# A change to a kernel

A Trainium2 kernel in Tile for eight cores. Each change is traced through the code before it is run; then its result is given, and at the end why.

## The inputs

From the reference program:

~~~python
D_MODEL = 1024
BATCH = 1
SEQ = 512
DEPTH = 2
HEAD_DIM = 64
EPS = 1e-6
N_BRANCH = 3
CONV_WIDTH = D_MODEL
CONV_KERNEL = 31
RET_HEADS = 4
RET_QK_DIM = D_MODEL // RET_HEADS
RET_V_DIM = 2 * RET_QK_DIM
RET_CHUNK = 128
RET_THETA = 10000.0
ATTN_HEADS = D_MODEL // HEAD_DIM
ATTN_KV_HEADS = 4
ATTN_WINDOW = 128
ATTN_BLOCK = 128
ROPE_THETA = 500000.0
ROPE_DIM = HEAD_DIM // 4
IN_SPLITS = (
    2 * CONV_WIDTH,
    CONV_WIDTH,
    RET_HEADS * RET_QK_DIM,
    RET_HEADS * RET_QK_DIM,
    RET_HEADS * RET_V_DIM,
    RET_HEADS * RET_V_DIM,
    ATTN_HEADS * HEAD_DIM,
    ATTN_KV_HEADS * HEAD_DIM,
    ATTN_KV_HEADS * HEAD_DIM,
    ATTN_HEADS * HEAD_DIM,
    N_BRANCH * D_MODEL,
)
IN_WIDTH = sum(IN_SPLITS)
kernel_name = 'hybrid_conv_retention_swa_encoder'
_drawn_inputs = setup_float32
def setup_float32(seed: int = 0) -> dict:
    key = jax.random.key(0)
    ks = jax.random.split(key, 18)
    nrm = jax.random.normal
    f32 = jnp.float32
    ret_base = jnp.log(-jnp.log1p(-(2.0 ** (-5.0 - jnp.arange(RET_HEADS, dtype=f32)))))
    return {
        'x': nrm(ks[0], (BATCH, SEQ, D_MODEL), f32),
        'norm_g': 1.0 + 0.02 * nrm(ks[1], (DEPTH, D_MODEL), f32),
        'w_in': nrm(ks[2], (DEPTH, D_MODEL, IN_WIDTH), f32) * D_MODEL ** -0.5,
        'b_gate': 0.1 * nrm(ks[3], (DEPTH, N_BRANCH * D_MODEL), f32),
        'conv_dw': nrm(ks[4], (DEPTH, CONV_KERNEL, CONV_WIDTH), f32) * CONV_KERNEL ** -0.5,
        'conv_b': 0.02 * nrm(ks[5], (DEPTH, CONV_WIDTH), f32),
        'conv_ln_g': 1.0 + 0.02 * nrm(ks[6], (DEPTH, CONV_WIDTH), f32),
        'conv_ln_b': 0.02 * nrm(ks[7], (DEPTH, CONV_WIDTH), f32),
        'ret_decay': ret_base + 0.05 * nrm(ks[8], (DEPTH, 2, RET_HEADS), f32),
        'q_norm_g': 1.0 + 0.02 * nrm(ks[9], (DEPTH, HEAD_DIM), f32),
        'k_norm_g': 1.0 + 0.02 * nrm(ks[10], (DEPTH, HEAD_DIM), f32),
        'attn_sink': 0.5 * nrm(ks[11], (DEPTH, ATTN_HEADS), f32),
        'w_conv_out': nrm(ks[12], (DEPTH, CONV_WIDTH, D_MODEL), f32) * CONV_WIDTH ** -0.5,
        'w_ret_out': nrm(ks[13], (DEPTH, RET_HEADS * RET_V_DIM, D_MODEL), f32) * (RET_HEADS * RET_V_DIM) ** -0.5,
        'w_attn_out': nrm(ks[14], (DEPTH, ATTN_HEADS * HEAD_DIM, D_MODEL), f32) * (ATTN_HEADS * HEAD_DIM) ** -0.5,
        'w_out': nrm(ks[15], (DEPTH, D_MODEL, D_MODEL), f32) * D_MODEL ** -0.5,
    }
def setup_float32(seed=0):
    import zlib
    import numpy as np
    out = dict(_drawn_inputs(seed))
    spreads = {}
    factors = {'b_gate': 2.757,
     'conv_b': 5.323,
     'conv_ln_g': 8.0,
     'conv_ln_b': 8.0,
     'q_norm_g': 8.0,
     'k_norm_g': 8.0,
     'attn_sink': 8.0}
    for name, (base, spread) in spreads.items():
        noise = np.random.default_rng([zlib.crc32(name.encode()), seed]).standard_normal(out[name].shape)
        drawn = base * np.exp(spread * noise) if base else spread * noise
        out[name] = __import__('jax').numpy.asarray(drawn.astype(out[name].dtype))
    for name, factor in factors.items():
        out[name] = (out[name] * factor).astype(out[name].dtype)
    return out
def setup_inputs():
    return {k: jnp.asarray(v).astype(jnp.bfloat16) for k, v in setup_float32(0).items()}
~~~

## The kernel

This version passes the check below. Parts that the changes do not touch are left out, as marked.

~~~python
import numpy as np
import ml_dtypes
from concourse import mybir
import concourse.bass as bass
A = mybir.AluOpType
AF = mybir.ActivationFunctionType
AX = mybir.AxisListType
BF = mybir.dt.bfloat16
F32 = mybir.dt.float32
EPS = 1e-6
OFF = dict(a=0, b=1024, cg=2048, rq=3072, rk=4096, rv=5120, rg=7168, aq=9216, ak=10240, av=10496, ag=10752, gl=11776)
def input_shard_spec():
    return {}
def _consts():
    bf = ml_dtypes.bfloat16
    ident = np.eye(128, dtype=np.float32)
    pos = np.arange(512, dtype=np.float32)
    inv = (10000.0 ** (-np.arange(128, dtype=np.float32) / 128)).astype(np.float32)
    ang = inv[:, None] * pos[None, :]
    rcos, rsin = np.cos(ang), np.sin(ang)
    inv8 = (500000.0 ** (-np.arange(8, dtype=np.float32) / 8)).astype(np.float32)
    a8 = (pos[:, None] * inv8[None, :]).reshape(4, 128, 8).transpose(1, 0, 2)
    c8, s8 = np.cos(a8), np.sin(a8)
    arope = np.concatenate([c8, c8, -s8, s8], axis=2)
    i = np.arange(128)[:, None]
    j = np.arange(384)[None, :]
    mask = np.where((j >= i) & (j <= i + 256), 0.0, -1e30).astype(np.float32)
    w = np.zeros((8, 8, 4), np.float32)
# ... lines 29 to 35 stand in the diff
    out = outs[0]
# ... lines 37 to 43 stand in the diff
            inc = cc.remote_dma_broadcast_einops(dst, src, remote_sem=recv, **pat)
            cc.wait_inc(recv, inc, acquire=[dst])
    with tc.sbuf_pool(name="const", bufs=1) as cp, tc.sbuf_pool(name="wgt", bufs=1) as wp, \
            tc.sbuf_pool(name="act", bufs=1) as ap, tc.sbuf_pool(name="tmp", bufs=2) as tp, \
            tc.psum_pool(name="mm", bufs=5) as mm, tc.psum_pool(name="tr", bufs=3) as tr:
        xt = ap.tile([128, 4, 1024], BF, name="xt", tag="call")
        for rb in range(4):
            nc.sync.dma_start(out=xt[:, rb, :], in_=ins["x"][0, rb * 128:(rb + 1) * 128, :])
# ... lines 52 to 159 stand in the diff
        for rb in range(4):
            sq = tp.tile([128, 1024], BF, name="sq", tag="sq")
            nc.scalar.activation(out=sq[:], in_=xt[:, rb, :], func=AF.Square, accum_out=ss0[:, rb:rb + 1])
            ms = tp.tile([128, 1], F32, name="ms")
            nc.vector.tensor_scalar(out=ms[:], in0=ss0[:, rb:rb + 1], scalar1=1.0 / 1024, scalar2=EPS, op0=A.mult, op1=A.add)
            rsqrt(rs0[:, rb:rb + 1], ms[:], 1)
            xs = tp.tile([128, 1024], BF, name="xs", tag="xs")
            nc.vector.tensor_scalar(out=xs[:], in0=xt[:, rb, :], scalar1=rs0[:, rb:rb + 1], scalar2=None, op0=A.mult)
            ps = tr.tile([128, 2, 512], BF, name="trp")
            psv = ps[:].rearrange("p a (b r) -> p (a b) r", b=4)
# ... lines 170 to 183 stand in the diff
            av = ap.tile([128, 4, 64], BF, name="av")
            for rb in range(4):
                ps = mm.tile([128, 512], F32, name="mmp")
                for k in range(8):
                    nc.tensor.matmul(ps[:], hT[:, k, rb * 128:(rb + 1) * 128], W["vqkv"][:, k, :], start=(k == 0), stop=(k == 7))
# ... lines 189 to 196 stand in the diff
                nc.scalar.copy(out=q[:, 0, :], in_=p1[:])
                nc.scalar.copy(out=q[:, 1, :], in_=p2[:])
                m1 = tp.tile([128, 2, 512], BF, name="m1", tag="sq")
                m2 = tp.tile([128, 2, 512], BF, name="m2", tag="xs")
                nc.vector.tensor_tensor(out=m1[:, 0, :], in0=q[:, 0, :], in1=rcs[:, 0, :], op=A.mult)
                nc.vector.tensor_tensor(out=m1[:, 1, :], in0=q[:, 1, :], in1=rcs[:, 0, :], op=A.mult)
                nc.vector.tensor_tensor(out=m2[:, 0, :], in0=q[:, 1, :], in1=rcs[:, 1, :], op=A.mult)
                nc.vector.tensor_tensor(out=m2[:, 1, :], in0=q[:, 0, :], in1=rcs[:, 1, :], op=A.mult)
                t = ap.tile([128, 2, 512], BF, name=n + "T")
# ... lines 206 to 219 stand in the diff
            nc.vector.tensor_reduce(out=sa[:], in_=sqk[:].rearrange("p b (h d) -> p (b h) d", d=64), op=A.add, axis=AX.X)
            nc.vector.tensor_scalar(out=sa[:], in0=sa[:], scalar1=1.0 / 64, scalar2=EPS, op0=A.mult, op1=A.add)
            ra = tp.tile([128, 12], F32, name="ra")
# ... lines 223 to 229 stand in the diff
            nc.vector.tensor_copy(out=qn4[:, :, 0:3, 16:64], in_=av4[:, :, :, 16:64])
            r1 = tp.tile([128, 4, 3, 16], F32, name="r1")
            r2 = tp.tile([128, 4, 3, 16], F32, name="r2")
            def rope(lo, hi):
                return arope[:, :, lo:hi].unsqueeze(2).to_broadcast([128, 4, 3, hi - lo])
            nc.vector.tensor_tensor(out=r1[:], in0=av4[:, :, :, 0:16], in1=rope(0, 16), op=A.mult)
            nc.vector.tensor_tensor(out=r2[:, :, :, 0:8], in0=av4[:, :, :, 8:16], in1=rope(16, 24), op=A.mult)
# ... lines 237 to 242 stand in the diff
                nc.tensor.transpose(tps[:, 1, rb * 128:(rb + 1) * 128], qn[:, rb, 128:256], ident[:])
# ... lines 244 to 269 stand in the diff
                for jb in range(4):
                    nc.tensor.matmul(ps[:, 0:256], sT[:, jb, rb * 128:(rb + 1) * 128], rv[:, jb, :], start=(jb == 0), stop=(jb == 3))
                nc.scalar.copy(out=ro[:, rb, :], in_=ps[:, 0:256])
                bs = tp.tile([128, 6], F32, name="bs")
                nc.vector.bn_stats(out=bs[:], in_=ps[:, 0:256])
# ... lines 275 to 307 stand in the diff
                    pt = tp.tile([128, 384], BF, name="pt")
                    nc.scalar.copy(out=pt[:, 0:n], in_=pps[:, 0, 0:n])
# ... lines 310 to 321 stand in the diff
            aall = ap.tile([128, 8, 512], BF, name="aall", tag="aall")
            exchange(aall[:], aact[:], "a", repeat="R p f -> S p R f")
            cgt = gate2(colproj(W["cg"]), "cgt")
            rgt = []
            for b2 in range(2):
                ps = mm.tile([128, 512], F32, name="mmp")
                for r in range(2):
                    rb = 2 * b2 + r
                    for k in range(8):
                        nc.tensor.matmul(ps[:, r * 256:(r + 1) * 256], hT[:, k, rb * 128:(rb + 1) * 128], W["rg"][:, k, :],
                                         start=(k == 0), stop=(k == 7))
                rgt.append(gate2(ps, f"rgt{b2}"))
            sv = sall[:].rearrange("p r (b s) -> p r b s", s=4)
            wv = wsel[:].unsqueeze(2).to_broadcast([128, 8, 4, 4])
# ... lines 336 to 338 left out
            nc.vector.tensor_reduce(out=mom[:], in_=t0[:].rearrange("p r b s -> p b s r"), op=A.add, axis=AX.X)
            sv2 = sall[:].rearrange("p r (b t s) -> p r (b t) s", t=2, s=2)
            mom2 = mom[:].rearrange("p b (t s) -> p (b t) s", s=2)
            dv = tp.tile([128, 8, 8], F32, name="cmb1")
            nc.vector.tensor_tensor(out=dv[:], in0=sv2[:, :, :, 0], in1=mom2[:, :, 0].unsqueeze(1).to_broadcast([128, 8, 8]), op=A.subtract)
            nc.vector.tensor_tensor(out=dv[:], in0=dv[:], in1=dv[:], op=A.mult)
            dw4 = dv[:].rearrange("p r (b t) -> p r b t", t=2)
            w2 = wsel[:].rearrange("p r (t s) -> p r t s", s=2)[:, :, :, 0].unsqueeze(2).to_broadcast([128, 8, 4, 2])
# ... lines 347 to 354 stand in the diff
            for rb in range(4):
                yn = tp.tile([128, 128], BF, name="yn")
# ... lines 357 to 369 stand in the diff
            for rb in range(4):
                rn = tp.tile([128, 256], BF, name="rn")
                nc.vector.tensor_scalar(out=rn[:], in0=ro[:, rb, :], scalar1=mom[:, rb, 2:3], scalar2=rstd[:, 2 * rb + 1:2 * rb + 2],
                                        op0=A.subtract, op1=A.mult)
                nc.vector.tensor_tensor(out=rn[:], in0=rn[:], in1=rgt[rb // 2][:, (rb % 2) * 256:(rb % 2) * 256 + 256], op=A.mult)
                for t in range(2):
                    nc.tensor.transpose(rps[:, t, rb * 128:(rb + 1) * 128], rn[:, t * 128:(t + 1) * 128], ident[:])
            ract = ap.tile([128, 2, 512], BF, name="ract")
            nc.scalar.copy(out=ract[:, 0, :], in_=rps[:, 0, :])
            nc.vector.tensor_copy(out=ract[:, 1, :], in_=rps[:, 1, :])
            rall = ap.tile([128, 8, 1024], BF, name="rall", tag="rall")
            exchange(rall[:], ract[:].rearrange("p t f -> p (t f)"), "r", repeat="R p f -> S p R f")
            gl = []
# ... lines 383 to 389 stand in the diff
                for k in range(kk):
                    nc.tensor.matmul(ps[:], w[:, k, :], src(k), start=(k == 0), stop=(k == kk - 1))
                m = tp.tile([128, 512], BF, name=name)
                nc.vector.scalar_tensor_tensor(out=m[:], in0=g[:], scalar=1.0, in1=ps[:], op0=A.add, op1=A.mult)
                return m
            ma = proj(W["attn"], lambda k: aall[:, k, :], 8, gl[2], "mga")
            mc = proj(W["conv"], lambda k: call[:, k, :], 8, gl[0], "mgc")
            nc.vector.tensor_tensor(out=ma[:], in0=ma[:], in1=mc[:], op=A.add)
            mr = proj(W["ret"], lambda k: rall[:, k // 2, (k % 2) * 512:(k % 2) * 512 + 512], 16, gl[1], "mgr")
            mg = ap.tile([128, 512], BF, name="mg")
            nc.vector.tensor_tensor(out=mg[:], in0=ma[:], in1=mr[:], op=A.add)
# ... lines 401 to 438 stand in the diff
~~~

## The check

Each version is built for the chip and then run in the instruction-level simulator with its race detector on. The run must end, and the outputs must be finite and agree with the reference within bounds. A version can fail by a data race, a semaphore race, a deadlock, NaN or inf, wrong values, a read of memory that it has not written, or a refusal by the build. The simulator fills memory that was never written with NaN and refuses most reads of bytes that still belong to an earlier tile. Tile gives a tile its slot at its first write; tiles of one tag take their slots in the order in which the code first writes them, while other ready work may be reordered; a deadlock over slots is found when the kernel is built. The race detector takes semaphore waits and drains, with what follows from them, as order. Queue order serves between TensorE's matmuls and transposes, except in the row-tile case below; on another engine it does not order a compute instruction's write after an earlier compute instruction's read, whatever the distance. It also counts as data races, when nothing orders them, two engines on one PSUM bank and 32-partition quadrant, reads included; two matmuls from different row tiles of one tiling mode into one bank and quadrant; and two Pool instructions in which different Q7 cores both read or both write the same 16 partitions, the cores being counted from each operand's start partition. A wait on an engine's compute instruction covers its earlier compute instructions. Most reads of SBUF or PSUM bytes last written under another tensor's name are refused, padding included.

## Change 1, to the kernel above

~~~diff
--- before.py
+++ after.py
@@ -29,7 +29,8 @@
     for p in range(8):
         w[p, :, 0:2] = 1.0 / 8
         w[p, 2 * (p // 2):2 * (p // 2) + 2, 2:4] = 0.5
-    return dict(ident=ident.astype(bf), rcs=np.stack([rcos, rsin], 1).astype(bf), arope=arope.astype(np.float32),
+    i32 = np.tile(np.eye(32, dtype=np.float32), (4, 1))
+    return dict(i32=i32.astype(bf), ident=ident.astype(bf), rcs=np.stack([rcos, rsin], 1).astype(bf), arope=arope.astype(np.float32),
                 mask=mask, wsel=w.reshape(8, 32))
 def kernel(tc, ins, outs):
     nc = tc.nc
@@ -37,7 +38,10 @@
     G = [list(range(8))]
     C = {k: nc.inline_tensor(v, name="tbl_" + k) for k, v in _consts().items()}
     pid = nc.sync.partition_id()
-    half = nc.s_assert_within(pid >> 1, 0, 3)
+    half = nc.s_assert_within(pid >> 1, 0, 3, skip_runtime_bounds_check_because="partition_id is in range(8)")
+    pidg = nc.gpsimd.partition_id()
+    halfg = nc.s_assert_within(pidg >> 1, 0, 3, skip_runtime_bounds_check_because="partition_id is in range(8)")
+    pida = nc.scalar.partition_id()
     def exchange(dst, src, tag, **pat):
         with tc.collective(replica_groups=G, shared_outs=[dst], sems=1, stream=tag) as cc:
             (recv,) = cc.sems
@@ -52,108 +56,84 @@
         ident = cp.tile([128, 128], BF, name="ident")
         nc.scalar.dma_start(out=ident[:], in_=C["ident"][:, :])
         V = cp.tile([96, 128], BF, name="V")
-        NV = 45
-        for l in range(2):
-            o = l * NV
-            nc.sync.dma_start(out=V[o:o + 8, :], in_=ins["norm_g"][l, :].rearrange("(k p) -> k p", p=128))
-            nc.sync.dma_start(out=V[o + 8:o + 39, :], in_=ins["conv_dw"][l, :, bass.ds(pid * 128, 128)])
-            nc.sync.dma_start(out=V[o + 39:o + 40, :], in_=ins["conv_b"][l:l + 1, bass.ds(pid * 128, 128)])
-            nc.sync.dma_start(out=V[o + 40:o + 41, :], in_=ins["conv_ln_g"][l:l + 1, bass.ds(pid * 128, 128)])
-            nc.sync.dma_start(out=V[o + 41:o + 42, :], in_=ins["conv_ln_b"][l:l + 1, bass.ds(pid * 128, 128)])
-            nc.sync.dma_start(out=V[o + 42:o + 45, :],
-                              in_=ins["b_gate"][l, :].rearrange("(b d) -> b d", b=3)[:, bass.ds(pid * 128, 128)])
-        def load_in(l):
+        own = bass.ds(pida * 128, 128)
+        nc.scalar.dma_start(out=V[0:16, :], in_=ins["norm_g"][:, :].rearrange("l (k p) -> (l k) p", p=128))
+        nc.scalar.dma_start(out=V[16:78, :], in_=ins["conv_dw"][:, :, :].rearrange("l k c -> (l k) c")[:, own])
+        nc.scalar.dma_start(out=V[78:80, :], in_=ins["conv_ln_g"][:, own])
+        nc.scalar.dma_start(out=V[80:82, :], in_=ins["conv_ln_b"][:, own])
+        nc.scalar.dma_start(out=V[82:88, :], in_=ins["b_gate"][:, :].rearrange("l (b d) -> (l b) d", b=3)[:, own])
+        LNG, LNB, BG = 78, 80, 82
+        def seg(l, dst, off, width, sel):
+            nc.sync.dma_start(out=dst, in_=ins["w_in"][l][:, bass.ds(sel * width + off, width)].rearrange("(k p) c -> p k c", p=128))
+        def load_early(l):
             W = {}
-            w = ins["w_in"][l]
-            def seg(dst, off, width, sel):
-                nc.sync.dma_start(out=dst, in_=w[:, bass.ds(sel * width + off, width)].rearrange("(k p) c -> p k c", p=128))
             W["vqkv"] = wp.tile([128, 8, 512], BF, name="w_vqkv")
-            seg(W["vqkv"][:, :, 0:256], OFF["rv"], 256, pid)
-            seg(W["vqkv"][:, :, 256:384], OFF["aq"], 128, pid)
-            seg(W["vqkv"][:, :, 384:448], OFF["ak"], 64, half)
-            seg(W["vqkv"][:, :, 448:512], OFF["av"], 64, half)
-            for n in ("rq", "rk"):
+            seg(l, W["vqkv"][:, :, 0:256], OFF["rv"], 256, pid)
+            seg(l, W["vqkv"][:, :, 256:384], OFF["aq"], 128, pid)
+            seg(l, W["vqkv"][:, :, 384:448], OFF["ak"], 64, half)
+            seg(l, W["vqkv"][:, :, 448:512], OFF["av"], 64, half)
+            for n in ("rk", "rq"):
                 W[n] = wp.tile([128, 8, 256], BF, name="w_" + n)
-                seg(W[n][:], OFF[n], 256, half)
+                seg(l, W[n][:], OFF[n], 256, half)
             for n in ("b", "a"):
                 W[n] = wp.tile([128, 8, 128], BF, name="w_" + n)
-                seg(W[n][:], OFF[n], 128, pid)
-            W["rg"] = wp.tile([128, 8, 256], BF, name="w_rg")
-            seg(W["rg"][:], OFF["rg"], 256, pid)
-            for n, o in (("ag", OFF["ag"]), ("cg", OFF["cg"]), ("gl0", OFF["gl"]), ("gl1", OFF["gl"] + 1024), ("gl2", OFF["gl"] + 2048)):
-                W[n] = wp.tile([128, 8, 128], BF, name="w_" + n)
-                seg(W[n][:], o, 128, pid)
+                seg(l, W[n][:], OFF[n], 128, pid)
             return W
-        def load_out(l, W):
+        def load_late(l, W, after=None):
+            def tile(shape, name):
+                t = wp.tile(shape, BF, name=name)
+                if after is not None:
+                    nc.vector.tensor_copy(out=t[0:1, 0, 0:1], in_=after[0:1, 0, 0:1])
+                return t
+            for n, o, wd in (("cg", OFF["cg"], 128), ("ag", OFF["ag"], 128), ("rg", OFF["rg"], 256), ("gl0", OFF["gl"], 128),
+                             ("gl1", OFF["gl"] + 1024, 128), ("gl2", OFF["gl"] + 2048, 128)):
+                W[n] = tile([128, 8, wd], "w_" + n)
+                seg(l, W[n][:], o, wd, pid)
             for n, k, kk in (("attn", "w_attn_out", 8), ("conv", "w_conv_out", 8), ("ret", "w_ret_out", 16)):
-                W[n] = wp.tile([128, kk, 128], BF, name="wo_" + n)
+                W[n] = tile([128, kk, 128], "wo_" + n)
                 nc.sync.dma_start(out=W[n][:], in_=ins[k][l, :, bass.ds(pid * 128, 128)].rearrange("(k p) c -> p k c", p=128))
-            W["out"] = wp.tile([128, 8, 1024], BF, name="wo_out")
+            W["out"] = tile([128, 8, 1024], "wo_out")
             nc.sync.dma_start(out=W["out"][:], in_=ins["w_out"][l].rearrange("(k p) c -> p k c", p=128))
-        W = load_in(0)
-        load_out(0, W)
+        W = load_early(0)
+        load_late(0, W)
+        rcs = cp.tile([128, 2, 512], BF, name="rcs")
+        nc.gpsimd.dma_start(out=rcs[:], in_=C["rcs"][:, :, :])
         arope = cp.tile([128, 4, 32], F32, name="arope")
-        nc.scalar.dma_start(out=arope[:], in_=C["arope"][:, :, :])
-        rcs = cp.tile([128, 2, 512], BF, name="rcs")
-        nc.scalar.dma_start(out=rcs[:], in_=C["rcs"][:, :, :])
+        nc.gpsimd.dma_start(out=arope[:], in_=C["arope"][:, :, :])
+        qkg = cp.tile([128, 2, 2, 64], BF, name="qkg")
+        nc.gpsimd.dma_start(out=qkg[:, :, 0, :], in_=ins["q_norm_g"][:, :].unsqueeze(0).to_broadcast([128, 2, 64]))
+        nc.gpsimd.dma_start(out=qkg[:, :, 1, :], in_=ins["k_norm_g"][:, :].unsqueeze(0).to_broadcast([128, 2, 64]))
+        rdec = cp.tile([128, 2, 2], BF, name="rdec")
+        nc.gpsimd.dma_start(out=rdec[:], in_=ins["ret_decay"][:, :, bass.ds(halfg, 1)].rearrange("l t o -> (l t) o").unsqueeze(0).to_broadcast([128, 4, 1]).rearrange("p (l t) o -> p l (t o)", l=2))
+        sinkb = cp.tile([128, 2, 2], BF, name="sinkb")
+        nc.gpsimd.dma_start(out=sinkb[:], in_=ins["attn_sink"][:, bass.ds(pidg * 2, 2)].unsqueeze(0).to_broadcast([128, 2, 2]))
+        i32 = cp.tile([128, 32], BF, name="i32")
+        nc.gpsimd.dma_start(out=i32[:], in_=C["i32"][:, :])
         mask = cp.tile([128, 384], F32, name="mask")
-        nc.scalar.dma_start(out=mask[:], in_=C["mask"][:, :])
+        nc.gpsimd.dma_start(out=mask[:], in_=C["mask"][:, :])
+        cbrow = cp.tile([128, 2, 128], BF, name="cbrow")
+        nc.gpsimd.dma_start(out=cbrow[:], in_=ins["conv_b"][:, bass.ds(pidg * 128, 128)].unsqueeze(0).to_broadcast([128, 2, 128]))
         wsel = cp.tile([128, 8, 4], F32, name="wsel")
-        nc.sync.dma_start(out=wsel[:].rearrange("p a b -> p (a b)"), in_=C["wsel"][bass.ds(pid, 1), :].to_broadcast([128, 32]))
-        qkg = cp.tile([128, 2, 192], BF, name="qkg")
-        rdec = cp.tile([128, 2, 2], BF, name="rdec")
-        sinkb = cp.tile([128, 2, 2], BF, name="sinkb")
-        for l in range(2):
-            for h in range(2):
-                nc.scalar.dma_start(out=qkg[:, l, 64 * h:64 * h + 64], in_=ins["q_norm_g"][l:l + 1, :].to_broadcast([128, 64]))
-                nc.sync.dma_start(out=rdec[:, l, h:h + 1], in_=ins["ret_decay"][l, h:h + 1, bass.ds(half, 1)].to_broadcast([128, 1]))
-            nc.scalar.dma_start(out=qkg[:, l, 128:192], in_=ins["k_norm_g"][l:l + 1, :].to_broadcast([128, 64]))
-            nc.sync.dma_start(out=sinkb[:, l, :], in_=ins["attn_sink"][l:l + 1, bass.ds(pid * 2, 2)].to_broadcast([128, 2]))
-        g1row = cp.tile([64, 1024], BF, name="g1row")
-        nc.scalar.dma_start(out=g1row[:], in_=ins["norm_g"][1:2, :].to_broadcast([64, 1024]))
-        xo = cp.tile([64, 1024], BF, name="xo")
-        nc.sync.dma_start(out=xo[:], in_=ins["x"][0, bass.ds(pid * 64, 64), :])
-        nhalf = cp.tile([128, 16], F32, name="nhalf")
-        nc.gpsimd.memset(nhalf[:], -0.5)
-        def rsqrt(dst, src, n, p=128):
-            nc.gpsimd.tensor_tensor(out=dst, in0=src, in1=nhalf[0:p, 0:n], op=A.pow)
+        nc.gpsimd.dma_start(out=wsel[:].rearrange("p a b -> p (a b)"), in_=C["wsel"][bass.ds(pidg, 1), :].to_broadcast([128, 32]))
+        xo = ap.tile([64, 1024], BF, name="xo", tag="xo")
+        nc.gpsimd.dma_start(out=xo[:], in_=ins["x"][0, bass.ds(pidg * 64, 64), :])
+        onesf = cp.tile([64, 128], F32, name="onesf")
+        nc.vector.memset(onesf[:], 1.0)
+        onesb = cp.tile([128, 1], BF, name="onesb")
+        nc.vector.memset(onesb[:], 1.0)
+        def rsqrt(y, x, n, p=128, pool=tp):
+            i = pool.tile([128, 16], mybir.dt.int32, name="rsi")
+            t = pool.tile([128, 16], F32, name="rst")
+            nc.vector.tensor_scalar(out=i[0:p, 0:n], in0=x.bitcast(mybir.dt.int32), scalar1=1, scalar2=None, op0=A.logical_shift_right)
+            nc.vector.tensor_scalar(out=y.bitcast(mybir.dt.int32), in0=i[0:p, 0:n], scalar1=-1.0, scalar2=float(0x5f3759df), op0=A.mult, op1=A.add)
+            for _ in range(3):
+                nc.vector.scalar_tensor_tensor(out=t[0:p, 0:n], in0=y, scalar=-0.5, in1=y, op0=A.mult, op1=A.mult)
+                nc.vector.tensor_tensor(out=t[0:p, 0:n], in0=t[0:p, 0:n], in1=x, op=A.mult)
+                nc.vector.scalar_tensor_tensor(out=y, in0=t[0:p, 0:n], scalar=1.5, in1=y, op0=A.add, op1=A.mult)
         vps = tr.tile([128, 2, 512], BF, name="trp")
-        nc.tensor.transpose(vps[:, 0, 0:90], V[0:90, :], ident[0:90, 0:90])
-        VT = cp.tile([128, 2, NV], F32, name="VT")
-        nc.vector.tensor_copy(out=VT[:].rearrange("p l v -> p (l v)"), in_=vps[:, 0, 0:90])
-        VH = cp.tile([128, 2, 5], F32, name="VH")
-        nc.vector.tensor_scalar(out=VH[:], in0=VT[:, :, 40:45], scalar1=0.5, scalar2=None, op0=A.mult)
-        dwb = cp.tile([128, 2, 31], BF, name="dwb")
-        nc.vector.tensor_scalar(out=dwb[:], in0=VT[:, :, 8:39], scalar1=0.5, scalar2=None, op0=A.mult)
-        qkgf = cp.tile([128, 2, 192], F32, name="qkgf")
-        nc.vector.tensor_copy(out=qkgf[:, :, 0:128], in_=qkg[:, :, 0:128])
-        nc.vector.tensor_scalar(out=qkgf[:, :, 128:192], in0=qkg[:, :, 128:192], scalar1=0.125, scalar2=None, op0=A.mult)
-        sinkf = cp.tile([128, 2, 2], F32, name="sinkf")
-        nc.vector.tensor_copy(out=sinkf[:], in_=sinkb[:])
-        rel = ap.tile([128, 896], F32, name="rel", tag="aall")
-        nc.gpsimd.iota(rel[:], pattern=[[1, 896]], base=-384, channel_multiplier=-1, allow_small_or_imprecise_dtypes=True)
-        lg = cp.tile([128, 2, 2], F32, name="lg")
-        nc.scalar.activation(out=lg[:], in_=rdec[:], func=AF.Exp)
-        nlgf = cp.tile([128, 2], F32, name="nlgf")
-        nc.vector.tensor_scalar(out=nlgf[:], in0=lg[:, :, 0], scalar1=-1.0, scalar2=None, op0=A.mult)
-        ln16 = cp.tile([128, 1], F32, name="ln16")
-        nc.vector.memset(ln16[:], -float(np.log(16.0)))
-        band = []
-        for l in range(2):
-            t1 = ap.tile([128, 896], F32, name="bt1", tag="rall")
-            t2 = ap.tile([128, 896], F32, name="bt2", tag="sT")
-            nc.vector.tensor_scalar(out=t1[:], in0=rel[:], scalar1=0.0, scalar2=nlgf[:, l:l + 1], op0=A.max, op1=A.mult)
-            nc.vector.tensor_scalar(out=t2[:], in0=rel[:], scalar1=0.0, scalar2=lg[:, l, 1:2], op0=A.min, op1=A.mult)
-            nc.vector.tensor_tensor(out=t1[:], in0=t1[:], in1=t2[:], op=A.add)
-            bnd = cp.tile([128, 896], F32, name=f"band{l}")
-            nc.scalar.activation(out=bnd[:], in_=t1[:], func=AF.Exp, bias=ln16[:])
-            band.append(bnd)
-        def make_diag(l):
-            d = cp.tile([128, 31, 128], BF, name="diag", tag="diag")
-            nc.gpsimd.tensor_tensor(out=d[:], in0=ident[:].unsqueeze(1).to_broadcast([128, 31, 128]),
-                                    in1=dwb[:, l, :].unsqueeze(2).to_broadcast([128, 31, 128]), op=A.mult)
-            return d
-        diag = make_diag(0)
+        nc.tensor.transpose(vps[:, 0, 0:88], V[0:88, :], ident[0:88, 0:88])
+        VT = cp.tile([128, 88], F32, name="VT")
+        nc.vector.tensor_copy(out=VT[:], in_=vps[:, 0, 0:88])
         hT = ap.tile([128, 8, 512], BF, name="hT", tag="hT")
         ss0 = cp.tile([128, 4], F32, name="ss0")
         rs0 = cp.tile([128, 4], F32, name="rs0")
@@ -170,14 +150,67 @@
             for k in range(8):
                 nc.tensor.transpose(psv[:, k, :], xs[:, k * 128:(k + 1) * 128], ident[:])
             nc.vector.tensor_tensor(out=hT[:, :, rb * 128:(rb + 1) * 128], in0=psv,
-                                    in1=VT[:, 0, 0:8].unsqueeze(2).to_broadcast([128, 8, 128]), op=A.mult)
-        xres = xo
+                                    in1=VT[:, 0:8].unsqueeze(2).to_broadcast([128, 8, 128]), op=A.mult)
+        def constants():
+            K = {}
+            K["VH"] = cp.tile([128, 10], F32, name="VH")
+            nc.vector.tensor_scalar(out=K["VH"][:], in0=VT[:, LNG:88], scalar1=0.5, scalar2=None, op0=A.mult)
+            K["qkgf"] = cp.tile([128, 2, 3, 64], F32, name="qkgf")
+            for h in range(2):
+                nc.vector.tensor_copy(out=K["qkgf"][:, :, h, :], in_=qkg[:, :, 0, :])
+            nc.vector.tensor_scalar(out=K["qkgf"][:, :, 2, :], in0=qkg[:, :, 1, :], scalar1=0.125, scalar2=None, op0=A.mult)
+            K["sinkf"] = cp.tile([128, 2, 2], F32, name="sinkf")
+            nc.vector.tensor_copy(out=K["sinkf"][:], in_=sinkb[:])
+            return K
+        def make_bands():
+            rel = ap.tile([128, 896], F32, name="rel", tag="aall")
+            nc.gpsimd.iota(rel[:], pattern=[[1, 896]], base=-384, channel_multiplier=-1, allow_small_or_imprecise_dtypes=True)
+            lg = cp.tile([128, 2, 2], F32, name="lg")
+            nc.scalar.activation(out=lg[:], in_=rdec[:], func=AF.Exp)
+            nlgf = cp.tile([128, 2], F32, name="nlgf")
+            nc.vector.tensor_scalar(out=nlgf[:], in0=lg[:, :, 0], scalar1=-1.0, scalar2=None, op0=A.mult)
+            ln16 = cp.tile([128, 1], F32, name="ln16")
+            nc.vector.memset(ln16[:], -float(np.log(16.0)))
+            bands = []
+            for l in range(2):
+                t1 = ap.tile([128, 896], F32, name="bt1", tag="rall")
+                t2 = ap.tile([128, 896], F32, name="bt2", tag="sT")
+                nc.gpsimd.tensor_scalar(out=t1[:], in0=rel[:], scalar1=0.0, scalar2=nlgf[:, l:l + 1], op0=A.max, op1=A.mult)
+                nc.gpsimd.tensor_scalar(out=t2[:], in0=rel[:], scalar1=0.0, scalar2=lg[:, l, 1:2], op0=A.min, op1=A.mult)
+                nc.gpsimd.tensor_tensor(out=t1[:], in0=t1[:], in1=t2[:], op=A.add)
+                bnd = cp.tile([128, 896], F32, name=f"band{l}")
+                nc.scalar.activation(out=bnd[:], in_=t1[:], func=AF.Exp, bias=ln16[:])
+                bands.append(bnd)
+            return bands
+        def make_taps():
+            E = cp.tile([128, 2, 40], BF, name="tapE")
+            nc.vector.memset(E[:], 0.0)
+            nc.vector.tensor_scalar(out=E[:, :, 4:35], in0=VT[:, 16:78].rearrange("p (l k) -> p l k", l=2), scalar1=0.5, scalar2=None, op0=A.mult)
+            P = cp.tile([128, 2, 4, 36], BF, name="tapP")
+            for g in range(4):
+                for j in range(4):
+                    nc.vector.tensor_copy(out=P[32 * j:32 * j + 32, :, g, :], in_=E[32 * g:32 * g + 32, :, j:j + 36])
+            Q = cp.tile([128, 2, 4, 9, 4], BF, name="tapQ")
+            Pv = P[:].rearrange("p l g (m s) -> p (l g) m s", s=4)
+            Qv = Q[:].rearrange("p l g m s -> p (l g) m s")
+            for s in range(4):
+                nc.vector.tensor_copy(out=Qv[:, :, :, s], in_=Pv[:, :, :, 3 - s])
+            return Q
+        def make_diag(l, Q):
+            D = cp.tile([128, 4, 9, 128], BF, name=f"diag{l}")
+            for g in range(4):
+                nc.gpsimd.tensor_tensor(out=D[:, g].rearrange("p m (s c) -> p (m s) c", c=32),
+                                        in0=Q[:, l, g].rearrange("p m s -> p (m s)").unsqueeze(2).to_broadcast([128, 36, 32]),
+                                        in1=i32[:].unsqueeze(1).to_broadcast([128, 36, 32]), op=A.mult)
+            return D
+        band, diag, K, xT = None, [], None, None
+        V4 = cp.tile([128, 4, 136], BF, name="V4")
+        nc.gpsimd.memset(V4[:], 0.0)
         for l in range(2):
             def colproj(w, c0=0):
                 ps = mm.tile([128, 512], F32, name="mmp")
                 for k in range(8):
-                    nc.tensor.matmul(ps[:], w[:, k, c0:c0 + 128], hT[:, k, :],
-                                     start=(k == 0), stop=(k == 7))
+                    nc.tensor.matmul(ps[:], w[:, k, c0:c0 + 128], hT[:, k, :], start=(k == 0), stop=(k == 7))
                 return ps
             rv = ap.tile([128, 4, 256], BF, name="rv")
             aqk = ap.tile([128, 4, 192], F32, name="aqk")
@@ -189,8 +222,11 @@
                 nc.scalar.copy(out=rv[:, rb, :], in_=ps[:, 0:256])
                 nc.vector.tensor_copy(out=aqk[:, rb, :], in_=ps[:, 256:448])
                 nc.scalar.copy(out=av[:, rb, :], in_=ps[:, 448:512])
+            if l == 0:
+                K = constants()
+                band = make_bands()
             rT = {}
-            for n in ("rq", "rk"):
+            for n in ("rk", "rq"):
                 p1 = colproj(W[n], 0)
                 p2 = colproj(W[n], 128)
                 q = tp.tile([128, 2, 512], BF, name="qraw")
@@ -206,14 +242,6 @@
                 nc.vector.tensor_tensor(out=t[:, 0, :], in0=m1[:, 0, :], in1=m2[:, 0, :], op=A.subtract)
                 nc.vector.tensor_tensor(out=t[:, 1, :], in0=m1[:, 1, :], in1=m2[:, 1, :], op=A.add)
                 rT[n] = t
-            pb = colproj(W["b"])
-            tb = tp.tile([128, 512], BF, name="tanh")
-            nc.scalar.activation(out=tb[:], in_=pb[:], func=AF.Tanh, scale=0.5)
-            pa = colproj(W["a"])
-            v = ap.tile([128, 544], BF, name="convv")
-            nc.gpsimd.memset(v[:, 0:15], 0.0)
-            nc.gpsimd.memset(v[:, 527:544], 0.0)
-            nc.vector.scalar_tensor_tensor(out=v[:, 15:527], in0=tb[:], scalar=1.0, in1=pa[:], op0=A.add, op1=A.mult)
             sqk = ap.tile([128, 4, 192], F32, name="sqk", tag="sT")
             nc.vector.tensor_tensor(out=sqk[:], in0=aqk[:], in1=aqk[:], op=A.mult)
             sa = tp.tile([128, 12], F32, name="sa")
@@ -223,7 +251,7 @@
             rsqrt(ra[:], sa[:], 12)
             nc.vector.tensor_tensor(out=aqk[:].rearrange("p b (h d) -> p (b h) d", d=64), in0=aqk[:].rearrange("p b (h d) -> p (b h) d", d=64),
                                     in1=ra[:].unsqueeze(2).to_broadcast([128, 12, 64]), op=A.mult)
-            nc.vector.tensor_tensor(out=aqk[:], in0=aqk[:], in1=qkgf[:, l, :].unsqueeze(1).to_broadcast([128, 4, 192]), op=A.mult)
+            nc.vector.tensor_tensor(out=aqk[:], in0=aqk[:], in1=K["qkgf"][:, l].rearrange("p h d -> p (h d)").unsqueeze(1).to_broadcast([128, 4, 192]), op=A.mult)
             qn = ap.tile([128, 4, 256], BF, name="qn")
             av4 = aqk[:].rearrange("p b (h d) -> p b h d", d=64)
             qn4 = qn[:].rearrange("p b (h d) -> p b h d", d=64)
@@ -237,6 +265,26 @@
             nc.vector.tensor_tensor(out=r2[:, :, :, 8:16], in0=av4[:, :, :, 0:8], in1=rope(24, 32), op=A.mult)
             nc.vector.tensor_tensor(out=qn4[:, :, 0:3, 0:16], in0=r1[:], in1=r2[:], op=A.add)
             nc.vector.tensor_copy(out=qn[:, :, 192:256], in_=qn[:, :, 128:192])
+            pb = colproj(W["b"])
+            tb = tp.tile([128, 512], BF, name="tanh")
+            nc.scalar.activation(out=tb[:], in_=pb[:], func=AF.Tanh, scale=0.5)
+            pa = colproj(W["a"])
+            vd = tp.tile([128, 4, 128], BF, name="vd")
+            nc.vector.scalar_tensor_tensor(out=vd[:].rearrange("p j t -> p t j"), in0=tb[:].rearrange("p (t j) -> p t j", j=4), scalar=1.0,
+                                           in1=pa[:].rearrange("p (t j) -> p t j", j=4), op0=A.add, op1=A.mult)
+            if l == 0:
+                Q = make_taps()
+                diag.append(make_diag(0, Q))
+            for g in range(4):
+                for j in range(4):
+                    eng = nc.vector if j % 2 else nc.gpsimd
+                    eng.tensor_copy(out=V4[32 * j:32 * j + 32, g, 4:132], in_=vd[32 * g:32 * g + 32, j, :])
+            sT = ap.tile([128, 4, 512], BF, name="sT", tag="sT")
+            for jb in range(4):
+                ps = mm.tile([128, 512], F32, name="mmp")
+                for t in range(2):
+                    nc.tensor.matmul(ps[:], rT["rk"][:, t, jb * 128:(jb + 1) * 128], rT["rq"][:, t, :], start=(t == 0), stop=(t == 1))
+                nc.vector.tensor_tensor(out=sT[:, jb, :], in0=ps[:], in1=band[l][:, 384 - jb * 128:896 - jb * 128], op=A.mult)
             tps = tr.tile([128, 2, 512], BF, name="trp")
             for rb in range(4):
                 nc.tensor.transpose(tps[:, 0, rb * 128:(rb + 1) * 128], qn[:, rb, 0:128], ident[:])
@@ -244,26 +292,22 @@
             qkT = ap.tile([128, 2, 512], BF, name="qkT")
             nc.scalar.copy(out=qkT[:], in_=tps[:])
             yps = mm.tile([128, 512], F32, name="mmp")
-            for k in range(31):
-                nc.tensor.matmul(yps[:], diag[:, k, :], v[:, k:k + 512], start=(k == 0), stop=(k == 30))
+            for g in range(4):
+                for m in range(9):
+                    nc.tensor.matmul(yps[:, g * 128:(g + 1) * 128], diag[l][:, g, m, :], V4[:, g, m:m + 128], start=(m == 0), stop=(m == 8))
             yb = tp.tile([128, 512], BF, name="yb")
-            nc.scalar.activation(out=yb[:], in_=yps[:], func=AF.Identity, bias=VT[:, l, 39:40])
+            nc.scalar.copy(out=yb[:], in_=yps[:])
             stat = ap.tile([128, 4, 4], F32, name="stat")
             ytp = tr.tile([128, 2, 512], BF, name="trp")
-            for rb in range(4):
-                nc.tensor.transpose(ytp[:, 0, rb * 128:(rb + 1) * 128], yb[:, rb * 128:(rb + 1) * 128], ident[:])
+            for g in range(4):
+                nc.tensor.transpose(ytp[:, 0, g * 128:(g + 1) * 128], yb[:, g * 128:(g + 1) * 128], ident[:])
             yr = ap.tile([128, 4, 128], BF, name="yr")
-            nc.scalar.copy(out=yr[:], in_=ytp[:, 0, :].rearrange("p (b c) -> p b c", b=4))
+            nc.vector.tensor_tensor(out=yr[:].rearrange("p s (g c) -> p g s c", g=4), in0=ytp[:, 0, :].rearrange("p (g s c) -> p g s c", g=4, s=4),
+                                    in1=cbrow[:, l, :].rearrange("p (g c) -> p g c", g=4).unsqueeze(2).to_broadcast([128, 4, 4, 32]), op=A.add)
             for rb in range(4):
                 bs = tp.tile([128, 6], F32, name="bs")
                 nc.vector.bn_stats(out=bs[:], in_=yr[:, rb, :])
                 nc.vector.bn_aggr(out=stat[:, rb, 0:2], in_=bs[:])
-            sT = ap.tile([128, 4, 512], BF, name="sT", tag="sT")
-            for jb in range(4):
-                ps = mm.tile([128, 512], F32, name="mmp")
-                for t in range(2):
-                    nc.tensor.matmul(ps[:], rT["rk"][:, t, jb * 128:(jb + 1) * 128], rT["rq"][:, t, :], start=(t == 0), stop=(t == 1))
-                nc.vector.tensor_tensor(out=sT[:, jb, :], in0=ps[:], in1=band[l][:, 384 - jb * 128:896 - jb * 128], op=A.mult)
             ro = ap.tile([128, 4, 256], BF, name="ro")
             for rb in range(4):
                 ps = mm.tile([128, 512], F32, name="mmp")
@@ -275,33 +319,44 @@
                 nc.vector.bn_aggr(out=stat[:, rb, 2:4], in_=bs[:])
             sall = ap.tile([128, 8, 16], F32, name="sall")
             exchange(sall[:], stat[:].rearrange("p b s -> p (b s)"), "st", repeat="R p f -> S p R f")
+            def gate2(ps, name):
+                t = tp.tile([128, 512], BF, name="tanh")
+                nc.scalar.activation(out=t[:], in_=ps[:], func=AF.Tanh, scale=0.5)
+                g = ap.tile([128, 512], BF, name=name)
+                nc.vector.scalar_tensor_tensor(out=g[:], in0=t[:], scalar=1.0, in1=ps[:], op0=A.add, op1=A.mult)
+                return g
             mx = tp.tile([128, 8], F32, name="mx")
             sm = tp.tile([128, 8], F32, name="sm")
             es = tp.tile([128, 8], F32, name="es")
+            rec = tp.tile([128, 8], F32, name="rec")
             nmx = tp.tile([128, 8], F32, name="nmx")
             oT = mm.tile([128, 512], F32, name="mmp")
-            pT = {}
             for h in range(2):
+                cs = slice(4 * h, 4 * h + 4)
+                pp, win = [], []
                 for nb in range(4):
                     c = h * 4 + nb
                     ks, ke = max(0, nb - 1) * 128, min(4, nb + 2) * 128
                     n, wo = ke - ks, ks - (nb - 1) * 128
+                    win.append((ks, n))
                     ps = mm.tile([128, 512], F32, name="mmp")
                     nc.tensor.matmul(ps[:, 0:n], qkT[64 * h:64 * h + 64, 0, nb * 128:(nb + 1) * 128], qkT[64 * h:64 * h + 64, 1, ks:ke],
                                      start=True, stop=True)
                     s = tp.tile([128, 384], F32, name="sc")
                     nc.vector.tensor_tensor_reduce(out=s[:, 0:n], in0=ps[:, 0:n], in1=mask[:, wo:wo + n], scale=1.0,
-                                                   scalar=sinkf[:, l, h:h + 1], op0=A.add, op1=A.max, accum_out=mx[:, c:c + 1])
+                                                   scalar=K["sinkf"][:, l, h:h + 1], op0=A.add, op1=A.max, accum_out=mx[:, c:c + 1])
                     nc.vector.tensor_scalar(out=nmx[:, c:c + 1], in0=mx[:, c:c + 1], scalar1=-1.0, scalar2=None, op0=A.mult)
-                    p = tp.tile([128, 384], BF, name="p")
+                    p = ap.tile([128, 384], BF, name=f"p{nb}")
                     nc.scalar.activation(out=p[:, 0:n], in_=s[:, 0:n], func=AF.Exp, bias=nmx[:, c:c + 1], accum_out=sm[:, c:c + 1])
-                    nc.scalar.activation(out=es[:, c:c + 1], in_=sinkf[:, l, h:h + 1], func=AF.Exp, bias=nmx[:, c:c + 1])
-                    den = tp.tile([128, 1], F32, name="den")
-                    nc.vector.tensor_tensor(out=den[:], in0=sm[:, c:c + 1], in1=es[:, c:c + 1], op=A.add)
-                    rec = tp.tile([128, 1], F32, name="rec")
-                    nc.vector.reciprocal(out=rec[:], in_=den[:])
+                    pp.append(p)
+                nc.scalar.activation(out=es[:, cs], in_=nmx[:, cs], func=AF.Exp, bias=K["sinkf"][:, l, h:h + 1])
+                nc.vector.tensor_tensor(out=sm[:, cs], in0=sm[:, cs], in1=es[:, cs], op=A.add)
+                nc.vector.reciprocal(out=rec[:, cs], in_=sm[:, cs])
+                for nb in range(4):
+                    c = h * 4 + nb
+                    ks, n = win[nb]
                     pn = tp.tile([128, 384], BF, name="pn")
-                    nc.vector.tensor_scalar(out=pn[:, 0:n], in0=p[:, 0:n], scalar1=rec[:], scalar2=None, op0=A.mult)
+                    nc.vector.tensor_scalar(out=pn[:, 0:n], in0=pp[nb][:, 0:n], scalar1=rec[:, c:c + 1], scalar2=None, op0=A.mult)
                     pps = tr.tile([128, 2, 512], BF, name="trp")
                     for kb in range(n // 128):
                         nc.tensor.transpose(pps[:, 0, kb * 128:(kb + 1) * 128], pn[:, kb * 128:(kb + 1) * 128], ident[:])
@@ -310,12 +365,6 @@
                     for kb in range(n // 128):
                         nc.tensor.matmul(oT[64 * h:64 * h + 64, nb * 128:(nb + 1) * 128], av[:, ks // 128 + kb, :], pt[:, kb * 128:(kb + 1) * 128],
                                          start=(kb == 0), stop=(kb == n // 128 - 1), skip_group_check=True)
-            def gate2(ps, name):
-                t = tp.tile([128, 512], BF, name="tanh")
-                nc.scalar.activation(out=t[:], in_=ps[:], func=AF.Tanh, scale=0.5)
-                g = ap.tile([128, 512], BF, name=name)
-                nc.vector.scalar_tensor_tensor(out=g[:], in0=t[:], scalar=1.0, in1=ps[:], op0=A.add, op1=A.mult)
-                return g
             agt = gate2(colproj(W["ag"]), "agt")
             aact = ap.tile([128, 512], BF, name="aact")
             nc.vector.tensor_tensor(out=aact[:], in0=oT[:], in1=agt[:], op=A.mult)
@@ -347,8 +396,7 @@
             nc.vector.tensor_tensor(out=dw4, in0=dw4, in1=w2, op=A.mult)
             vs = tp.tile([128, 8], F32, name="vs")
             nc.vector.tensor_reduce(out=vs[:], in_=dv[:].rearrange("p r c -> p c r"), op=A.add, axis=AX.X)
-            nc.vector.tensor_tensor(out=vs[:], in0=vs[:], in1=mom2[:, :, 1], op=A.add)
-            nc.vector.tensor_scalar(out=vs[:], in0=vs[:], scalar1=EPS, scalar2=None, op0=A.add)
+            nc.vector.scalar_tensor_tensor(out=vs[:], in0=vs[:], scalar=EPS, in1=mom2[:, :, 1], op0=A.add, op1=A.add)
             rstd = tp.tile([128, 8], F32, name="rstd")
             rsqrt(rstd[:], vs[:], 8)
             cps = tr.tile([128, 2, 512], BF, name="trp")
@@ -357,13 +405,15 @@
                 nc.vector.tensor_scalar(out=yn[:], in0=yr[:, rb, :], scalar1=mom[:, rb, 0:1], scalar2=rstd[:, 2 * rb:2 * rb + 1],
                                         op0=A.subtract, op1=A.mult)
                 nc.tensor.transpose(cps[:, 0, rb * 128:(rb + 1) * 128], yn[:], ident[:])
+            lng, lnb = K["VH"][:, l:l + 1], K["VH"][:, 2 + l:3 + l]
             ct = tp.tile([128, 512], BF, name="tanh")
-            nc.scalar.activation(out=ct[:], in_=cps[:, 0, :], func=AF.Tanh, scale=VH[:, l, 0:1], bias=VH[:, l, 1:2])
+            nc.scalar.activation(out=ct[:], in_=cps[:, 0, :], func=AF.Tanh, scale=lng, bias=lnb)
             cu = tp.tile([128, 512], BF, name="cu")
-            nc.vector.tensor_scalar(out=cu[:], in0=cps[:, 0, :], scalar1=VH[:, l, 0:1], scalar2=VH[:, l, 1:2], op0=A.mult, op1=A.add)
+            nc.vector.tensor_scalar(out=cu[:], in0=cps[:, 0, :], scalar1=lng, scalar2=lnb, op0=A.mult, op1=A.add)
             nc.vector.scalar_tensor_tensor(out=cu[:], in0=ct[:], scalar=1.0, in1=cu[:], op0=A.add, op1=A.mult)
             cact = ap.tile([128, 512], BF, name="cact")
-            nc.vector.tensor_tensor(out=cact[:], in0=cu[:], in1=cgt[:], op=A.mult)
+            nc.vector.tensor_tensor(out=cact[:].rearrange("p (t s) -> p s t", s=4), in0=cu[:].rearrange("p (s t) -> p s t", s=4),
+                                    in1=cgt[:].rearrange("p (t s) -> p s t", s=4), op=A.mult)
             call = ap.tile([128, 8, 512], BF, name="call", tag="call")
             exchange(call[:], cact[:], "c", repeat="R p f -> S p R f")
             rps = tr.tile([128, 2, 512], BF, name="trp")
@@ -383,7 +433,7 @@
             for b in range(3):
                 ps = colproj(W[f"gl{b}"])
                 t = ap.tile([128, 512], BF, name=f"gl{b}")
-                nc.scalar.activation(out=t[:], in_=ps[:], func=AF.Tanh, scale=0.5, bias=VH[:, l, 2 + b:3 + b])
+                nc.scalar.activation(out=t[:], in_=ps[:], func=AF.Tanh, scale=0.5, bias=K["VH"][:, 4 + 3 * l + b:5 + 3 * l + b])
                 gl.append(t)
             def proj(w, src, kk, g, name):
                 ps = mm.tile([128, 512], F32, name="mmp")
@@ -401,38 +451,52 @@
             mrow = ap.tile([128, 8, 64], BF, name="mrow")
             exchange(mrow[:], mg[:].rearrange("p (s f) -> p s f", s=8), "m", rearrange="R p S f -> S p R f")
             if l == 0:
-                Wn = load_in(1)
-                diag = make_diag(1)
-            ops = [mm.tile([128, 512], F32, name="mmp") for _ in range(2)]
-            for c in range(2):
+                Wn = load_early(1)
+                diag.append(make_diag(1, Q))
+                xps = tr.tile([128, 2, 512], BF, name="trp")
                 for k in range(8):
-                    nc.tensor.matmul(ops[c][0:64, :], mrow[:, k, :], W["out"][:, k, c * 512:(c + 1) * 512], start=(k == 0), stop=(k == 7))
-            xn = ap.tile([64, 1024], F32 if l == 0 else BF, name=f"xn{l}")
-            for c in range(2):
-                nc.vector.scalar_tensor_tensor(out=xn[:, c * 512:(c + 1) * 512], in0=ops[c][0:64, :], scalar=0.25,
-                                               in1=xres[:, c * 512:(c + 1) * 512], op0=A.mult, op1=A.add)
+                    nc.tensor.transpose(xps[:, 0, k * 64:(k + 1) * 64], xo[:, k * 128:(k + 1) * 128], ident[0:64, 0:64])
+                xT = ap.tile([128, 512], F32, name="xT0")
+                nc.scalar.copy(out=xT[:], in_=xps[:, 0, :])
+            ops = mm.tile([128, 512], F32, name="mmp")
+            for c in range(8):
+                for k in range(8):
+                    nc.tensor.matmul(ops[:, c * 64:(c + 1) * 64], W["out"][:, k, c * 128:(c + 1) * 128], mrow[:, k, :], start=(k == 0), stop=(k == 7))
             if l == 0:
-                load_out(1, Wn)
+                xn = ap.tile([128, 512], F32, name="xT1")
+                nc.vector.scalar_tensor_tensor(out=xn[:], in0=ops[:], scalar=0.25, in1=xT[:], op0=A.mult, op1=A.add)
+                sq = tp.tile([128, 512], BF, name="sqx")
+                nc.scalar.activation(out=sq[:], in_=xn[:], func=AF.Square)
+                xg = tp.tile([128, 8, 64], F32, name="xg", tag="xs")
+                nc.vector.tensor_tensor(out=xg[:], in0=xn[:].rearrange("p (k c) -> p k c", k=8), in1=VT[:, 8:16].unsqueeze(2).to_broadcast([128, 8, 64]), op=A.mult)
+                sps = mm.tile([128, 512], F32, name="mmp")
+                for k in range(8):
+                    nc.tensor.matmul(sps[0:64, 0:1], sq[:, k * 64:(k + 1) * 64], onesb[:], start=(k == 0), stop=(k == 7))
+                ms = tp.tile([64, 1], F32, name="ms1")
+                nc.vector.tensor_scalar(out=ms[:], in0=sps[0:64, 0:1], scalar1=1.0 / 1024, scalar2=EPS, op0=A.mult, op1=A.add)
+                rs = tp.tile([64, 1], F32, name="rs1")
+                rsqrt(rs[:], ms[:], 1, 64)
+                dg = tp.tile([64, 64], F32, name="dg")
+                nc.vector.tensor_scalar(out=dg[:], in0=ident[0:64, 0:64], scalar1=rs[:], scalar2=None, op0=A.mult)
+                bps = mm.tile([128, 512], F32, name="mmp")
+                nc.tensor.matmul(bps[:, 0:64], onesf[:], dg[:], start=True, stop=True)
+                hm = ap.tile([128, 8, 64], BF, name="hm")
+                nc.vector.tensor_tensor(out=hm[:], in0=xg[:], in1=bps[:, 0:64].unsqueeze(1).to_broadcast([128, 8, 64]), op=A.mult)
+                hT = ap.tile([128, 8, 512], BF, name="hT2", tag="hT")
+                exchange(hT[:], hm[:], "h", repeat="R p k c -> S p k (R c)")
                 W = Wn
-                ss = tp.tile([64, 1], F32, name="ss1")
-                sq = tp.tile([64, 1024], BF, name="sq", tag="sq")
-                nc.scalar.activation(out=sq[:], in_=xn[:], func=AF.Square, accum_out=ss[:])
-                nc.vector.tensor_scalar(out=ss[:], in0=ss[:], scalar1=1.0 / 1024, scalar2=EPS, op0=A.mult, op1=A.add)
-                rs = tp.tile([64, 1], F32, name="rs1")
-                rsqrt(rs[:], ss[:], 1, 64)
-                dg = tp.tile([64, 64], BF, name="dg")
-                nc.vector.tensor_scalar(out=dg[:], in0=ident[0:64, 0:64], scalar1=rs[:], scalar2=None, op0=A.mult)
-                xg = tp.tile([64, 1024], BF, name="xg", tag="xs")
-                nc.vector.tensor_tensor(out=xg[:], in0=xn[:], in1=g1row[:], op=A.mult)
-                hp = mm.tile([128, 512], F32, name="mmp")
+                load_late(1, W, after=hT)
+                xT = xn
+            else:
+                xb = tp.tile([128, 512], BF, name="xb")
+                nc.vector.scalar_tensor_tensor(out=xb[:], in0=ops[:], scalar=0.25, in1=xT[:], op0=A.mult, op1=A.add)
+                fps = tr.tile([128, 2, 512], BF, name="trp")
                 for k in range(8):
-                    nc.tensor.matmul(hp[:, k * 64:(k + 1) * 64], xg[:, k * 128:(k + 1) * 128], dg[:], start=True, stop=True, skip_group_check=True)
-                hm = ap.tile([128, 512], BF, name="hm")
-                nc.scalar.copy(out=hm[:], in_=hp[:])
-                hT = ap.tile([128, 8, 512], BF, name="hT2", tag="hT")
-                exchange(hT[:], hm[:].rearrange("p (k c) -> p k c", k=8), "h", repeat="R p k c -> S p k (R c)")
-                xres = xn
-            else:
-                fin = ap.tile([64, 8, 1024], BF, name="fin", tag="rall")
-                exchange(fin[:], xn[:], "f", repeat="R p f -> S p R f")
-                nc.sync.dma_start(out=out[0].rearrange("(r p) d -> p r d", p=64), in_=fin[:])
+                    nc.tensor.transpose(fps[0:64, k // 4, (k % 4) * 128:(k % 4 + 1) * 128], xb[:, k * 64:(k + 1) * 64], ident[:])
+                xf = ap.tile([64, 2, 512], BF, name="xf", tag="xo")
+                fin = ap.tile([64, 8, 2, 512], BF, name="fin", tag="rall")
+                ov = out[0].rearrange("(r p) (a d) -> p r a d", p=64, a=2)
+                for a in range(2):
+                    (nc.scalar.copy if a == 0 else nc.vector.tensor_copy)(out=xf[:, a, :], in_=fps[0:64, a, :])
+                    exchange(fin[:, :, a, :], xf[:, a, :], f"f{a}", repeat="R p f -> S p R f")
+                    (nc.sync if a == 0 else nc.scalar).dma_start(out=ov[:, :, a, :], in_=fin[:, :, a, :])
~~~

### Trace

1. The hunks, in order.
 - `_consts`: adds `i32`, four stacked 32x32 identities.
 - Header: adds `pidg`, `halfg`, `pida`.
 - Loads: `V` is packed to 88 rows; `load_in`/`load_out` become `load_early`/`load_late`; small tables move to the gpsimd queue; `xo` moves to pool `act`; `cbrow`, `onesf`, `onesb` and `i32` are new; `rsqrt` moves to VectorE.
 - Constants become helpers. `make_taps` adds `tapE`, `tapP`, `tapQ`; `make_diag` allocates `diag0` and `diag1`; `V4` is new.
 - Layer body: polyphase convolution through `V4`, `vd` and the new diag; `sT` moves up; the softmax denominator is batched with `p0` to `p3`; `cact` is re-interleaved.
 - Tail: the output projection is transposed, with `xT0`, `xT1`, `sqx`, `xb`, `xf` and a split `fin`.

2. Do the rows of `V` match their readers? `norm_g` fills rows 0 to 15, `conv_dw` 16 to 77, ln_g 78 to 79, ln_b 80 to 81, `b_gate` 82 to 87. The transpose reads `V[0:88, :]`, all written. `VH` takes VT columns 78 to 87: `l` is ln_g, `2 + l` is ln_b, and `4 + 3 * l + b` is the gate, at most 9 of 10 columns. The indices agree.

3. Is the new `rsqrt` legal and accurate? The shift goes to an int32 tile. Then `-1*i + 0x5f3759df` runs in VectorE's fp32, which the Trainium skill's VectorE page calls exact only below 2^24, so the guess loses low bits only. Three rounds of `y*(1.5 - 0.5*x*y*y)` remove that. The widest call has n = 12 of 16 columns.

4. Is the polyphase convolution aligned? `V4[32j+c, g, 4+u]` holds time 4u+j. The tap is `E[32g+c, j+4m+3-s]`, which is weight k = j+4m-1-s. Input time minus output time is 4(m-4)+j-s, and adding 15 gives the same k. First trip m=0, j=0, s=0: E column 3, a zero. Middle m=4, j=2, s=1: column 20, k=16. Last m=8, j=3, s=0: column 38 of 40, a zero. `V4[:, g, m:m+128]` ends at 136, the tile's width, with its borders cleared by `memset(V4[:], 0.0)`. The values agree.

5. Does the phase order survive to `cact`? Output partitions are (s, c). The transposes give `ytp[t, g, (s c)]`, and `yr[p, s, (g c)]` is position 4p+s. After normalisation, cps columns are (s t), and the last multiply writes `"p (t s) -> p s t"` with `cgt` viewed likewise. Natural order is restored before the exchange.

6. Do accumulation groups in one bank spoil each other? `yps` runs g=0 through all nine m before g=1; `ops` runs c=0 through eight k before c=1. A start clears the bank's bits, not its data, and earlier groups are complete by then. No open sum is lost.

7. Tag orders. `sT` is written as bt2, bt2, sqk, sT, sqk, sT, each after the earlier tile's last reader. `xo` is last read by the xps transposes in layer 0, long before `xf`. `load_late(1, ...)` writes one element from `hT` before each DMA; the old `out` weight is last read by the `ops` matmuls, which precede the `hT` exchange. No cycle appears.

8. Pool and partitions: `memset(V4[:], 0.0)` covers 128 partitions, and later Pool copies write `V4[64:96]` with cores counted from their own start. Different cores write those partitions, so completion must order them. The write-after-write goes through the same tile, and Tile tracks it and owns the semaphores. The printed lines show no hidden aliasing that would defeat that.

9. Softmax: `es = exp(nmx + sink)` with `bias=K["sinkf"][:, l, h:h+1]` equals the old expression. `rec[:, cs]` is written before `rec[:, c:c+1]` is read, and the four p tiles stay live under distinct names.

10. Space. `diag` grew from one 7936-byte slot to two of 4*9*128*2 = 9216, and other tiles were added, so the total is formed in bytes per partition.
 - `wgt`: 8192 + 2*4096 + 2*2048 (b, a) + 2*2048 (cg, ag) + 4096 (rg) + 3*2048 + 2*2048 + 4096 + 16384 = 59392, unchanged.
 - `const`: diag 18432, bands 7168, rcs 2048, mask 1536, qkgf 1536, V4 1088, taps 1312, the rest about 3456; about 36576.
 - `act`: call, hT and aall 24576, rall 16384, sT 4096, xo 2048, giving 47104. The others: rv 2048, aqk 3072, av 512, rqT and rkT 4096, qn 2048, qkT 2048, stat 64, yr 1024, ro 2048, sall 512, p0 to p3 3072, four gates 4096, aact and cact 2048, ract 2048, gl 3072, mg and mrow 2048, xT0 and xT1 4096, hm 1024; 38976. Together 86080.

11. `tmp` has two slots per tag. One set: sq, xs, qraw 6144; r1, r2 1536; tanh, vd, yb 3072; sc 1536; pn, pt 1536; cu 1024; yn, rn 768; mga, mgc, mgr 3072; sqx, xb 2048; dg 256. That is 20992, doubled 41984, before the small statistics and the tiles of the lines left out.

12. The lower bound is 59392 + 36576 + 86080 + 41984 = 224032 bytes. The Trainium skill's SBUF page gives 224 KiB active per partition and about 208 KiB, 212992 bytes, after the DMA descriptor scratch. The excess is about 11 KB, and about 14 KB with the small tiles.

13. Is the method sound against the version that builds? The old `const` is about 27136 (one diag of 7936; g1row and xo 4096). The old `act` is 84096 (convv 1088, xn0 4096 and xn1 2048 in place of xo, p0 to p3, xT0 and xT1). The old `tmp` is about 39800. With 59392 that makes about 210430, which is below 212992 by about 2.5 KB. The same count fits the passing kernel and overflows after the change. Could sharing close the gap? `name=f"diag{l}"` has no tag, so two slots exist; p0 to p3 likewise; `xT0` and `xT1` are both live. No line gives back 11 KB. The pools all stay open together in one `with`.

14. Weighing. The arithmetic, indices and slot orders hold as traced. The Pool writes to `V4` are a lesser doubt that Tile's tracking should cover. The SBUF total exceeds the stated usable size on every schedule and would be met while building, before any run. The remaining doubt is whether the builder's limit is the 208 KiB figure or nearer the full 224 KiB, under which the total would fit narrowly. The forecast is a refusal by the build for lack of SBUF space.

Verdict before the run: the build refuses it (chance of passing: 36 in 100).

### Result

The version was refused by the build.

~~~text
ValueError: Not enough space for pool "tmp" with 43.8125 kb per partition, max_allocated=0 in MemoryType.SB. There was 30.0625 kb per partition left
Pool allocated at kernel.py:60
~~~

## Trying a fix

Steps 10 to 12 found this. The message's 43.8125 kb is pool "tmp", the 30.0625 kb what `const`, `wgt` and `act` leave. Short: 13.75 kb, or 14080 bytes. A shared `diag` slot frees 9216; moving `vd`, `sqx` and `xb`, each 2 x 1024, into tag `sq` frees 6144.

~~~diff
--- before.py
+++ after.py
@@ -198,5 +198,5 @@
             return Q
         def make_diag(l, Q):
-            D = cp.tile([128, 4, 9, 128], BF, name=f"diag{l}")
+            D = cp.tile([128, 4, 9, 128], BF, name=f"diag{l}", tag="diag")
             for g in range(4):
                 nc.gpsimd.tensor_tensor(out=D[:, g].rearrange("p m (s c) -> p (m s) c", c=32),
@@ -270,5 +270,5 @@
             nc.scalar.activation(out=tb[:], in_=pb[:], func=AF.Tanh, scale=0.5)
             pa = colproj(W["a"])
-            vd = tp.tile([128, 4, 128], BF, name="vd")
+            vd = tp.tile([128, 4, 128], BF, name="vd", tag="sq")
             nc.vector.scalar_tensor_tensor(out=vd[:].rearrange("p j t -> p t j"), in0=tb[:].rearrange("p (t j) -> p t j", j=4), scalar=1.0,
                                            in1=pa[:].rearrange("p (t j) -> p t j", j=4), op0=A.add, op1=A.mult)
@@ -466,5 +466,5 @@
                 xn = ap.tile([128, 512], F32, name="xT1")
                 nc.vector.scalar_tensor_tensor(out=xn[:], in0=ops[:], scalar=0.25, in1=xT[:], op0=A.mult, op1=A.add)
-                sq = tp.tile([128, 512], BF, name="sqx")
+                sq = tp.tile([128, 512], BF, name="sqx", tag="sq")
                 nc.scalar.activation(out=sq[:], in_=xn[:], func=AF.Square)
                 xg = tp.tile([128, 8, 64], F32, name="xg", tag="xs")
@@ -489,5 +489,5 @@
                 xT = xn
             else:
-                xb = tp.tile([128, 512], BF, name="xb")
+                xb = tp.tile([128, 512], BF, name="xb", tag="sq")
                 nc.vector.scalar_tensor_tensor(out=xb[:], in0=ops[:], scalar=0.25, in1=xT[:], op0=A.mult, op1=A.add)
                 fps = tr.tile([128, 2, 512], BF, name="trp")
~~~

Pool `tmp` falls to 37.8125 kb and 39.0625 kb are left, a margin of 1.25 kb. `make_diag(1, Q)` follows the last layer 0 read of `diag0`, and tag `sq` runs the four `sq` tiles of the first `rb` loop, then m1, m1, vd, sqx, m1, m1, vd, xb without a cycle. A hidden risk remains: `make_diag` and the Pool copies into `V4[64:96]` write the same partitions with different Q7 cores, which may be reported as a race. Chance of passing: 56 in 100.

The patched version passed the check.

The run confirms that the pools now fit; it was not made on a chip. The patch cures the fault for the check: 15360 bytes are freed. The three moves into tag `sq` were tested only together, but two would free 4096, 768 short beside the 9216. It gives up a second slot for `diag` and separate slots for `vd`, `sqx` and `xb`. The Pool race that the forecast feared was not reported.

## Why change 1 failed

Pools that stay open together must fit in one partition, and the limit is close to the 208 KiB that the Trainium skill's SBUF page calls usable: the counted `const`, `wgt` and `act` plus what was left come to 212832 bytes, within 160 of it. Before the change, `tag="diag"` kept one slot of 7936 bytes for both layers, and the total stayed about 2.5 KB below the limit. The change makes that two slots of 9216 bytes, and its other new tiles add the rest of the excess.

On a chip. The build refuses this version, so no program exists and nothing reaches a chip.

The trace in hindsight. Steps 10 to 13 decided it, by adding the four pools in bytes and testing the method against the version that builds; those steps hold. The result settles step 14's open doubt: the limit is near 208 KiB, not 224 KiB. The small statistics and the tiles of unprinted lines, which step 11 set aside, come to 44864 - 41984 = 2880 bytes. Step 13 asked whether sharing could close the gap: none of the four lines of the patch does so alone, but together they do. Step 8 closed on an assumption that Tile would order the Pool writes to `V4`; the patched version keeps those lines unchanged, and the check accepts them.

To carry over. When a change adds tags or enlarges tiles in pools that stay open together, as a name per layer in place of one tag does, add up every pool in padded bytes, each tag times its `bufs`, against the 208 KiB per partition, and try the same sum on the version that builds.
